# A change to a kernel

A Trainium2 kernel in raw Bass. Each change is traced through the code before it is run; then its result is given, and at the end why.

## The inputs

From the reference program:

~~~python
D_MODEL = 1024
BATCH = 1
SEQ = 512
DEPTH = 2
DEC_BATCH = 8
DEC_SEQ = 4
PAST_LEN = 2048
PAGE_SIZE = 128
MIX_WIDTH = D_MODEL
HEAD_DIM = 64
GLA_HEADS = 4
GLA_DV = (MIX_WIDTH // 2) // GLA_HEADS
GLA_DK = GLA_DV // 2
GLA_QK_W = GLA_HEADS * GLA_DK
GLA_V_W = GLA_HEADS * GLA_DV
GATE_RANK = 16
GATE_NORM = 16.0
GLA_CHUNK = 64
SWA_HEADS = (MIX_WIDTH - GLA_V_W) // HEAD_DIM
SWA_KV_HEADS = 2
SWA_GROUP = SWA_HEADS // SWA_KV_HEADS
SWA_Q_W = SWA_HEADS * HEAD_DIM
SWA_KV_W = SWA_KV_HEADS * HEAD_DIM
WINDOW = 128
ROT_DIM = HEAD_DIM // 4
ROPE_THETA = 500000.0
D_FF = 2816
EPS = 1e-6
IN_SPLITS = (GLA_QK_W, GLA_QK_W, GLA_V_W, GLA_V_W, GATE_RANK, SWA_Q_W, SWA_KV_W, SWA_KV_W)
IN_WIDTH = 2 * GLA_QK_W + 2 * GLA_V_W + GATE_RANK + SWA_Q_W + 2 * SWA_KV_W
kernel_name = 'hymba_gla_swa_macaron_step'
_drawn_inputs = setup_inputs
def setup_inputs(seed: int = 0) -> dict:
    key = jax.random.key(seed)
    ks = jax.random.split(key, 24)
    f32 = jnp.float32
    win_buf = min(WINDOW, PAST_LEN)
    def nrm(k, shape, scale):
        return jax.random.normal(k, shape, f32) * scale
    def gain(k, shape):
        return 1.0 + 0.02 * jax.random.normal(k, shape, f32)
    return {
        'x_prompt': nrm(ks[0], (BATCH, SEQ, D_MODEL), 1.0),
        'x_sample': nrm(ks[1], (DEC_BATCH, DEC_SEQ, D_MODEL), 1.0),
        'state_gla': nrm(ks[2], (DEPTH, DEC_BATCH, GLA_HEADS, GLA_DK, GLA_DV), 0.5),
        'cache_swa_k': nrm(ks[3], (DEPTH, DEC_BATCH, win_buf, SWA_KV_HEADS, HEAD_DIM), 1.0),
        'cache_swa_v': nrm(ks[4], (DEPTH, DEC_BATCH, win_buf, SWA_KV_HEADS, HEAD_DIM), 1.0),
        'norm_ffn1': gain(ks[5], (DEPTH, D_MODEL)),
        'w_ffn1_gu': nrm(ks[6], (DEPTH, D_MODEL, 2 * D_FF), D_MODEL ** -0.5),
        'w_ffn1_down': nrm(ks[7], (DEPTH, D_FF, D_MODEL), D_FF ** -0.5),
        'norm_mix': gain(ks[8], (DEPTH, D_MODEL)),
        'w_in': nrm(ks[9], (DEPTH, D_MODEL, IN_WIDTH), D_MODEL ** -0.5),
        'w_gate_up': nrm(ks[10], (DEPTH, GATE_RANK, GLA_QK_W), GATE_RANK ** -0.5),
        'b_gate': nrm(ks[11], (DEPTH, GLA_QK_W), 0.1),
        'gla_norm': gain(ks[12], (DEPTH, GLA_V_W)),
        'attn_sinks': nrm(ks[13], (DEPTH, SWA_HEADS), 0.5),
        'swa_norm': gain(ks[14], (DEPTH, SWA_Q_W)),
        'w_out': nrm(ks[15], (DEPTH, MIX_WIDTH, D_MODEL), MIX_WIDTH ** -0.5),
        'norm_ffn2': gain(ks[16], (DEPTH, D_MODEL)),
        'w_ffn2_gu': nrm(ks[17], (DEPTH, D_MODEL, 2 * D_FF), D_MODEL ** -0.5),
        'w_ffn2_down': nrm(ks[18], (DEPTH, D_FF, D_MODEL), D_FF ** -0.5),
        'norm_final': gain(ks[19], (D_MODEL,)),
    }
def setup_inputs(seed=0):
    import zlib
    import numpy as np
    out = dict(_drawn_inputs(seed))
    spreads = {}
    factors = {'norm_ffn1': 3.562,
     'gla_norm': 20.95,
     'attn_sinks': 4.601,
     'swa_norm': 12.931,
     'norm_ffn2': 6.334,
     'norm_final': 7.98}
    for name, (base, spread) in spreads.items():
        noise = np.random.default_rng([zlib.crc32(name.encode()), seed]).standard_normal(out[name].shape)
        drawn = base * np.exp(spread * noise) if base else spread * noise
        out[name] = __import__('jax').numpy.asarray(drawn.astype(out[name].dtype))
    for name, factor in factors.items():
        out[name] = (out[name] * factor).astype(out[name].dtype)
    return out
~~~

## The kernel

This version passes the check below. Parts that the changes do not touch are left out, as marked.

~~~python
from contextlib import ExitStack
import numpy as np
import concourse.bass as bass
from concourse import mybir
F32 = mybir.dt.float32
F32R = mybir.dt.float32r
I32 = mybir.dt.int32
ALU = mybir.AluOpType
ACT = mybir.ActivationFunctionType
AX_X = mybir.AxisListType.X
P = 128
D = 1024
DEPTH = 2
SEQ = 512
NB = 8
NT = 4
SAMP = NB * NT
T = SEQ + SAMP
TH = T // 2
KT = D // P
D_FF = 2816
FT = D_FF // P
# ... lines 23 to 31 left out
CH_GU = 2 * FT
CH_FFN = CH_GU + KT * DN_CH
# ... lines 34 to 38 left out
CH_MIX = CH_IN + KT
CH_LAYER = 2 * CH_FFN + CH_MIX
# ... lines 41 to 43 left out
PHASE = FT // 2
N1 = PHASE - PLAIN
ND = KT // 2
GU2 = N1 + ND
# ... lines 48 to 51 left out
WB = KH * P
# ... lines 53 to 65 left out
B_ORDER = ["n11", "n12", "n13", "n14", "T1", "n21", "n22", "n23", "n24", "T2", "T3", "T4"]
SLAB = {"B11": 0, "B12": 1, "T1": 2, "B21": 3, "B22": 4, "T3": 5, "T2": 0, "T4": 1}
GU_PAIR = [2, 0, 1, 0, 1, 2]
# ... lines 69 to 81 left out
def is_down(s):
    return N1 <= s < GU2 or s >= GU2 + PHASE
def tile_of(s):
    return PLAIN + s if s < N1 else PHASE + s - GU2
def place_of(f):
    g = f % PHASE
    if g < PLAIN:
        return "plain", g
    return ("left", "right")[(g - PLAIN) % 2], (g - PLAIN) // 2
def mixer_steps():
# ... lines 92 to 98 stand in the diff
            9: [("samp_q", 0)],
            10: [("gatef", 0)],
            11: [("gate", 0)],
# ... lines 102 to 121 left out
    values_first = [12, 14, 15]
    between = [("vtr", 0), ("vtr", 1), ("samp_s", 0)]
    steps = [("load", 0)]
# ... lines 125 to 131 stand in the diff
        if i in values_first:
            steps += values
        if name != "squares":
            steps.append(("evac", i))
        if u >= 0:
            if i not in values_first:
                steps += values
            steps += [x for x in mine if x in between]
            steps += [("score", u)] * (0 <= u < n)
            steps += [("ptr", u - 1)] * (0 <= u - 1 < n)
            steps += [x for x in mine if x[0] in ("rope", "samp_q", "gate", "decay", "keys")]
            steps += [("nrm", u)] * (0 <= u < n)
            mine = [x for x in mine if x not in steps]
        steps += mine
    return steps
def trunk(nc, xT, stream, gains, lparams, wa1, wa2, cos_t, sin_t, swa_mask, samp_mask, gla_mask,
          glas_mask, bmask, ident_d, s0_d, kc_d, vc_d, y_d, s_p_d, kv_p_d, s_s_d, k_s_d, v_s_d):
# ... lines 149 to 158 left out
    with ctx:
        big = plan["at"]
        plan["at"] += 4 * 7 * 2 * TH * 4 + FT * 2 * U
        rhs = [sb("rhs0", [P, KH, 2, 7, TH], F32R, at=big + 34 * U), sb("rhs1", [P, KH, 2, 7, TH], F32R, at=big)]
        act_c = [sb("act_c0", [P, NPAIR, 2, 7, TH], F32R, at=big),
                 sb("act_c1", [P, NPAIR, 2, 7, TH], F32R, at=big + 34 * U)]
# ... lines 165 to 167 left out
        hs = [h_end, h_mid]
# ... lines 169 to 195 left out
        lp = sb("lp", [P, 52])
# ... lines 197 to 260 left out
        ps = ctx.enter_context(nc.psum_tensor("ps", [P, 8, 512], F32))
# ... lines 262 to 281 left out
        def banks(s, first, count, step=1):
# ... lines 283 to 310 left out
        def qd_data(hh):
            rows = slice(hh * HD, (hh + 1) * HD)
            step = SAMP + NT
            first = qd[hh][rows, :, 0:(NB - 1) * step].rearrange("p h (b n) -> p h b n", n=step)[:, :, :, 0:NT]
# ... lines 315 to 325 left out
        def sem(name):
            return ctx.enter_context(nc.semaphore(name))
# ... lines 328 to 354 left out
        rs_spread = sem("rs_spread")
# ... lines 356 to 363 left out
        b_step = sem("b_step")
# ... lines 365 to 372 left out
        norm_summed = sem("norm_summed")
        norm_root = sem("norm_root")
        rs_copied = sem("rs_copied")
# ... lines 376 to 381 stand in the diff
        x_kept = sem("x_kept")
        rs_ready = sem("rs_ready")
        lp_loaded = sem("lp_loaded")
# ... lines 385 to 388 left out
        y_ready = sem("y_ready")
        y_stored = sem("y_stored")
# ... lines 391 to 404 left out
        first, last = m[m_names[0]].num, m[m_names[-1]].num
        m_range = range(min(first, last), max(first, last) + 1)
# ... lines 407 to 421 left out
        def is_final(l, half):
            return half == 1 and l + 1 == DEPTH
        def part_count(l, half, t, hf):
            return ((2 * l + half) * KT + t) * 2 + hf + 1
# ... lines 426 to 434 left out
        def _(sp):
            def whole(l, p, c):
                n = l * PL_LAYER + p
                if n >= RAW:
                    sp.wait_ge(lo_ready, n + 1 - RAW)
                sp.dma_start(w_raw[:, p % RAW, :], stream[l * CH_LAYER + c]).then_inc(raw_loaded[p % RAW], 16)
            def block(l, half, s, name):
                part = 0 if name in ("A11", "A21") else WB
                src = l * CH_LAYER + half * (CH_FFN + CH_MIX) + (name[1] == "2")
                src += CH_GU + 3 * down_before(0, 0, s) if is_down(s) else 2 * tile_of(s)
                done = blk_loaded[name + "ab"[s % 2] if name == "A22" else name]
                sp.dma_start(source(name, s, l), stream[src, :, part:part + WB]).then_inc(done, 16)
            def after_sum(n, name):
                sp.wait_ge(sum_made, n * 4 + SUMS.index(name) + 1)
            def after_low(n, name):
                sp.wait_ge(pool_low, n * 5 + POOL_LOW.index(name) + 1)
            def unit_blocks(l, half, s):
                n = unit(l, half, s)
                if s == 0:
                    ch = l * PL_LAYER + half * PL_H1 + PL_GU
                    sp.wait_ge(lo_ready, ch - 1)
                    block(l, half, s, "A11")
                    block(l, half, s, "A12")
                    sp.wait_ge(lo_ready, ch)
# ... lines 459 to 472 left out
            def plain_block(l, half, s, i):
                d = down_before(l, half, s)
                src = l * CH_LAYER + half * (CH_FFN + CH_MIX) + CH_GU + 3 * down_before(0, 0, s) + 2
                sp.wait_ge(pl_low, 2 * d + i)
                sp.dma_start(pl_raw[:, :], stream[src, :, i * PB:(i + 1) * PB]).then_inc(pl_loaded, 16)
            def ffn_half(l, half):
                pb, cb = half * PL_H1, half * (CH_FFN + CH_MIX)
                for p in range(1 if l == half == 0 else 0 if half else 2, PL_GU):
                    whole(l, pb + p, cb + p)
# ... lines 482 to 489 left out
                if not half or l + 1 < DEPTH:
                    src = l * CH_LAYER + (CH_LAYER if half else CH_FFN)
                    after_sum(n, "S4")
                    after_low(n, "A12")
                    sp.dma_start(w_raw[:, 0, :], stream[src]).then_inc(raw_loaded[0], 16)
                    after_sum(n, "S3")
                    after_low(n, "A22")
                    sp.dma_start(w_raw[:, 1, :], stream[src + 1]).then_inc(raw_loaded[1], 16)
                plain_block(l, half, NU - 1, 1)
            whole(0, 0, 0)
            for n in range(X_ACT, KT):
                sp.dma_start(x[:, n, :], xT[:, n, :]).then_inc(x_loaded[n], 16)
            sp.dma_start(ident[:, :], ident_d).then_inc(start_loaded, 16)
            sp.dma_start(bm[:, :], bmask).then_inc(start_loaded, 16)
            for l in range(DEPTH):
                ffn_half(l, 0)
# ... lines 506 to 515 stand in the diff
            pool.memset(ones[:, :], 1.0).then_inc(ones_set, 1)
            def low(l, p):
                pool.wait_ge(hi_ready, l * PL_LAYER + p + 1)
# ... lines 519 to 529 left out
            def plain_low(l, half, s, i):
                pool.wait_ge(pl_high, 2 * down_before(l, half, s) + i + 1)
                if first_down(s):
                    f = tile_of(s - 1)
                    if i == 0:
                        pool.wait_ge(a_made, tiles(l, half, f) + 1)
                    else:
                        pool.wait_ge(c_step, pairs(l, half, f) * 4 + 4)
                pool.tensor_tensor(pl_lo[i][:, :], pl_raw[:, :], pl_hi[i][:, :].bitcast(F32),
                                   ALU.subtract).then_inc(pl_low, 1)
# ... lines 540 to 575 left out
            def add_square(l, p, n):
# ... lines 577 to 580 left out
                else:
                    pool.wait_ge(part_sq, part_count(l, p // 2, n, 1))
# ... lines 583 to 589 left out
            def scale_s0():
                pool.wait_ge(m["go_done"], 1)
                for i in range(2):
                    part = s0[:, 4 * i:4 * i + 4, :, :]
# ... lines 594 to 631 left out
        def _(pe):
# ... lines 633 to 680 left out
            def final_sum():
# ... lines 682 to 685 left out
                for hf in range(2):
                    pe.wait_ge(part_sq, part_count(DEPTH - 1, 1, KT - 1, hf))
# ... lines 688 to 690 left out
            def final_spread():
                pe.wait_ge(rs_ready, DEPTH * 3 + 1)
                for j in range(4):
                    ins = quarter_spread(j)
                    if j % 2:
                        ins.then_inc(rs_spread, 1)
            def norm_spread(phase):
# ... lines 698 to 700 left out
                ins.then_inc(rs_spread, 1)
# ... lines 702 to 712 left out
            def plain_product(s, i, at, hf):
                for k in range(PLAIN):
                    for w, side in ((pl_hi[i], 0), (pl_lo[i], 0), (pl_hi[i], 1)):
                        ins = pe.matmul(bank(s, at), w[:, k * P:(k + 1) * P], act_p[:, k, side, hf * TH:(hf + 1) * TH],
# ... lines 717 to 723 left out
            def banks_free(l, half, s, op):
                if s == 0 and op == "A11":
                    pe.wait_ge(gate_scaled, (2 * l + half + 1) * PLAIN)
                    pe.wait_ge(act_ready, plains(l, half, PLAIN - 1))
                elif s == 1 and op == "A11":
                    pe.wait_ge(act_ready, plains(l, half, PLAIN - 1) + 1)
# ... lines 730 to 735 stand in the diff
                    f = tile_of(s - 2)
                    kind, _ = place_of(f)
                    if kind == "plain" and op == "A11":
# ... lines 739 to 751 left out
            def window(l, half, s):
                n, d = unit(l, half, s), down_before(l, half, s)
                if first_down(s):
                    pe.wait_ge(act_ready, plains(l, half, tile_of(s - 1) // PHASE * PHASE + PLAIN - 1) + 1)
# ... lines 756 to 761 left out
                for op in OPS:
# ... lines 763 to 769 left out
                    elif op == "S4":
                        pe.wait_ge(w_made, n + 1)
                    elif op == "S3":
# ... lines 773 to 778 stand in the diff
                        pe.wait_ge(top_silu, gu_before(l, half, s) + 1)
                    if first_down(s) and op in OPS[0:3]:
                        act_wait(l, half, s, op, NPAIR - 1)
# ... lines 782 to 798 left out
            def ffn_half(l, half):
# ... lines 800 to 805 left out
                for q in range(PL_GU):
# ... lines 807 to 810 left out
                    dst, slot = pair(GU_PAIR[q]), ring_slot(l, half * PL_H1 + q)
# ... lines 812 to 854 left out
            def mixer(l):
                ch = l * PL_LAYER + PL_MIX
                stage = l * 3 + 1
                for pos, (step, i) in enumerate(STEPS):
                    if step == "in":
# ... lines 860 to 864 left out
                        dst = pair(job_pair(i))
# ... lines 866 to 899 left out
                    elif step == "vstr":
                        pe.wait_ge(m["in_used"], JOBS.index("vS") + 1)
                        pe.wait_ge(rs_copied, l * 3 + 2)
                        for tb in range(5):
                            w = P if tb < 4 else SAMP
                            dst = ps[0:w, 6, tb * P:(tb + 1) * P] if tb < 4 else ps[0:w, 7, 0:P]
# ... lines 906 to 962 left out
                    elif step == "samp_t":
                        pe.wait_ge(m["normed"], len(UNITS) + 1)
                        pe.wait_ge(m["attn_out"], len(UNITS))
                        src = s_tile(0)
# ... lines 967 to 1143 left out
        def _(act):
            def high_part(l, p, freed=None):
                act.wait_ge(raw_loaded[p % RAW], l * (PL_LAYER // RAW * 16) + (p // RAW + 1) * 16)
                if freed is None:
                    act.wait_ge(chunk_done, l * PL_LAYER + p + 1 - RING)
                else:
                    act.wait_ge(prod_done, freed)
                act.activation(w_hi[:, ring_slot(l, p), :], w_raw[:, p % RAW, :], ACT.Copy).then_inc(hi_ready, 1)
            def square(l, n):
                act.wait_ge(x_ready, x_count(l, n))
                act.activation(h_mid[:, 0, n, :], pair((n + 2) % 4), ACT.Copy,
                               scale=lp[:, LG + KT + n:LG + KT + n + 1])
                if n >= 3:
                    act.wait_ge(sq_added, (l * 3 + 1) * (KT - 2) + n - 2)
                dst = ssum[:, :] if n == 0 else sq_buf[:, n % 2, :]
                act.activation(halves(dst), pair((n + 2) % 4), ACT.Square).then_inc(sq_made, 1)
                act.activation(halves(x[:, n, :]), pair((n + 2) % 4), ACT.Copy).then_inc(x_kept, 1)
            def out_part(l, half, s, i):
                t, hf, at = ((0, 0, 0), (0, 1, 2), (1, 0, 0), (1, 1, 1))[i]
                n, p = 2 * (s - GU2 - PHASE) + t, half * 2
                part = slice(hf * TH, (hf + 1) * TH)
                act.wait_ge(x_out, down_before(l, half, s) * 4 + i + 1)
# ... lines 1166 to 1172 stand in the diff
                act.activation(dst, src, ACT.Square).then_inc(part_sq, 1)
                if not is_final(l, half):
                    act.activation(x[:, n, part], src, ACT.Copy).then_inc(part_kept, 1)
            def root(phase):
                act.wait_ge(norm_summed, phase + 1)
                act.activation(nrt, ps[:, 6, 0:QT], ACT.Sqrt, bias=eps[:, :], scale=1.0 / D).then_inc(norm_root, 1)
            def rs_copy(phase):
                act.wait_ge(rs_spread, phase + 1)
                act.activation(halves(rs[:, :]), pair(3), ACT.Copy).then_inc(rs_copied, 1)
            def unit_high(l, half, s, op):
# ... lines 1183 to 1195 left out
                act.activation(operand(w_hi, j, l), source(op, s, l), ACT.Copy).then_inc(op_high, 1)
            def plain_high(l, half, s, i):
# ... lines 1198 to 1201 left out
                act.activation(pl_hi[i][:, :], pl_raw[:, :], ACT.Copy).then_inc(pl_high, 1)
            def act_part(l, half, f, src):
                act.wait_ge(a_made, tiles(l, half, f) + 1)
                act.activation(halves(act_p[:, f % PHASE, 0, :]), src, ACT.Copy).then_inc(act_high, 1)
            def left_part(l, half, s):
# ... lines 1207 to 1211 left out
                act.activation(b12_buf, bank(s, 1), ACT.Copy).then_inc(c_kept, 1)
                act.activation(act_c[half][:, j, 0, 0, :], bank(s, 0), ACT.Copy).then_inc(c_high, 1)
            def left_side(l, half, s):
# ... lines 1215 to 1217 left out
                act.activation(act_c[half][:, j, 0, 6, :], t1_buf, ACT.Copy).then_inc(c_high, 1)
            def right_part(l, half, s, i):
                f = tile_of(s)
                n, j = pairs(l, half, f), place_of(f)[1]
                if i == 0:
                    act.wait_ge(c_step, n * 4 + 2)
                    act.activation(act_c[half][:, j, 0, 3, :], t2_buf[:, :], ACT.Copy).then_inc(c_high, 1)
                    act.activation(act_c[half][:, j, 0, 1:3, :], banks(s, 0, 2), ACT.Copy).then_inc(c_high, 1)
                else:
                    act.wait_ge(c_step, n * 4 + 4)
                    act.activation(act_c[half][:, j, 0, 4:6, :], banks(s, 1, 2), ACT.Copy).then_inc(c_high, 1)
            def stage(l, half, s):
                n = unit(l, half, s)
                act.wait_ge(blk_loaded["A22" + "ab"[s % 2]], pair_loads(l, half, s))
                if s == 0:
                    act.wait_ge(b_step, (2 * l + half) * len(B_ORDER) + B_ORDER.index("n24") + 1)
                else:
                    act.wait_ge(dve_low, n * 2 - 1)
                act.activation(ps[:, 6, 0:WB], source("A22", s, l), ACT.Copy).then_inc(staged, 1)
# ... lines 1237 to 1239 left out
                act.activation(ps[:, 7, 0:WB], source("A11", s, l), ACT.Copy).then_inc(staged, 1)
# ... lines 1241 to 1245 left out
            def rhs_high(l, half, right):
                made = {"B11": "n14", "B21": "n24", "B22": "n24"}.get(right, right)
                act.wait_ge(b_step, (2 * l + half) * len(B_ORDER) + B_ORDER.index(made) + 1)
                act.activation(rhs[half][:, :, 0, RHS.index(right), :], b_tmp[half][:, SLAB[right], :, :],
                               ACT.Copy).then_inc(b_high, 1)
            def silu_top(l, half, s):
                act.wait_ge(prod_done, unit(l, half, s) * 7 + 4)
                act.wait_ge(a_made, tiles(l, half, tile_of(s)))
                act.activation(g_buf[:, 0, 0:TH], bank(s, 0), ACT.Silu).then_inc(top_silu, 1)
            def window(l, half, s):
# ... lines 1256 to 1284 left out
                act.activation(scratch(half, s)[0], bank(s, 0), ACT.Copy).then_inc(copied, 1)
# ... lines 1286 to 1303 left out
                if s >= GU2 + PHASE:
                    if s == GU2 + PHASE:
# ... lines 1306 to 1310 left out
                if not is_down(s):
                    act.wait_ge(t_made, n + 1)
                    act.activation(g_buf[:, 0, TH:T], g_buf[:, 0, TH:T], ACT.Silu).then_inc(silu_done, 1)
                elif s >= GU2 + PHASE:
# ... lines 1315 to 1318 left out
                next_chunk(3, 7)
            def ffn_half(l, half):
                pb = half * PL_H1
# ... lines 1322 to 1327 stand in the diff
                rs_copy(l * 3 + half * 2)
                if first:
                    first_high(3)
                plain_silu(l, half, 0)
# ... lines 1332 to 1341 stand in the diff
                rhs_high(l, half, "B21")
                rhs_high(l, half, "B22")
                stage(l, half, 0)
# ... lines 1345 to 1356 left out
                if is_final(l, half):
# ... lines 1358 to 1360 left out
            def mixer(l):
                c0 = PL_MIX
                steps = [0]
                def link(ins):
                    steps[0] += 1
                    ins.then_inc(m["a_step"], 1)
                    act.wait_ge(m["a_step"], steps[0])
                for pos, (step, i) in enumerate(STEPS):
# ... lines 1369 to 1392 left out
                    elif step == "vstr":
                        act.wait_ge(m["vst_done"], 1)
                        act.activation(vs_tok[:, 0:4, :], ps[:, 6, :].rearrange("p (b n) -> p b n", b=4),
                                       ACT.Copy).then_inc(m["vst_out"], 1)
                        act.activation(vs_tok[0:SAMP, 4, :], ps[0:SAMP, 7, 0:P],
                                       ACT.Copy).then_inc(m["vst_out"], 1)
# ... lines 1399 to 1408 left out
                    elif step == "ptr":
# ... lines 1410 to 1413 left out
                        act.activation(p_t[:, 0:1024].rearrange("p (a n) -> p a n", a=4)[:, :, o:256],
                                       ps[:, 6:8, :].rearrange("p b n -> p (b n)")
                                       .rearrange("p (a n) -> p a n", a=4)[:, :, o:256],
                                       ACT.Copy).then_inc(m["pt_out"], 1)
                    elif step == "samp_t":
                        act.wait_ge(m["st_done"], 1)
                        act.wait_ge(m["pv_done"], len(UNITS))
                        act.activation(p_t[:, 0:256], ps[:, 6, 0:256], ACT.Copy).then_inc(m["st_out"], 1)
                        act.activation(p_t[0:SAMP, 256:512], ps[0:SAMP, 6, 256:512],
                                       ACT.Copy).then_inc(m["st_out"], 1)
# ... lines 1424 to 1448 left out
                    elif step == "kltr":
# ... lines 1450 to 1454 left out
                        else:
                            act.activation(klT[:, 4, :], ps[:, 4, 0:2 * P],
                                           ACT.Copy).then_inc(m["kl_out"], 1)
                    elif step == "fourfold":
# ... lines 1459 to 1465 left out
                        act.activation(sq_buf[:, 1, 0:4 * P].rearrange("p (h q t) -> p h q t", h=4, q=4),
                                       vG[:, :, SEQ:T].unsqueeze(2).to_broadcast([P, 4, 4, SAMP]),
                                       ACT.Copy).then_inc(m["fourfold"], 1)
# ... lines 1469 to 1478 left out
                    elif step == "ssq":
                        act.wait_ge(m["so_out"], 1)
                        act.activation(sq_tile(i), qS[:, i, :], ACT.Square).then_inc(m["ssq"], 1)
                    elif step == "s_norm":
                        act.wait_ge(m["ssum_done"], 1)
                        act.activation(halves(sq_tile(0)), pair(job_pair(JOBS.index("squares"))), ACT.Sqrt,
                                       bias=eps[:, :], scale=1.0 / (4 * P)).then_inc(m["s_root"], 1)
                    elif step == "smix":
                        act.wait_ge(m["mix_made"], i + 1)
                        act.activation(mixed(i)[0], qS[:, i, :], ACT.Copy).then_inc(m["mix_high"], 1)
                    elif step == "gmix":
                        out, cols = gla_out(i)
                        act.wait_ge(m["gmix_made"], i + 1)
                        act.activation(mixG_hi[:, :, cols], out, ACT.Copy).then_inc(m["gmix_high"], 1)
                    elif step == "o":
# ... lines 1494 to 1502 left out
                        act.activation(q, q, ACT.Sqrt, bias=eps[:, :], scale=1.0 / P).then_inc(m["o_root"], 1)
                    elif step == "gs_o":
# ... lines 1505 to 1508 left out
                        act.activation(rt[:, 0:1], rt[:, 0:1], ACT.Sqrt, bias=eps[:, :],
                                       scale=1.0 / P).then_inc(m["go_root"], 1)
# ... lines 1511 to 1519 left out
                for n in range(KT):
                    square(l, n)
                    if n % 2:
                        high_part(l, c0 + CH_IN + 4 + n // 2 + RING)
# ... lines 1524 to 1529 left out
            def first_high(q):
                act.wait_ge(raw_loaded[q % RAW], (q // RAW + 1) * 16)
                act.activation(w_hi[:, q, :], w_raw[:, q % RAW, :], ACT.Copy).then_inc(hi_ready, 1)
            first_high(0)
            act.wait_ge(lp_loaded, 16)
            for n in range(KT):
                act.wait_ge(x_loaded[n], 16)
                act.activation(h_end[:, 0, n, :], x[:, n, :], ACT.Copy,
                               scale=g_first[:, n:n + 1]).then_inc(h_high, 1)
            for n in range(KT):
                if n >= 4:
                    act.wait_ge(sq_folded, n - 2)
                act.activation(first_square(n), halves(x[:, n, :]), ACT.Square).then_inc(sq_ready, 1)
                if n == 3:
# ... lines 1544 to 1550 stand in the diff
                act.dma_start(lp[:, :], lparams[l]).then_inc(lp_loaded, 16)
                ffn_half(l, 0)
# ... lines 1553 to 1558 stand in the diff
                return [8 + i if i < 8 else i - 8 if i < 16 else i for i in range(32)]
            def first_low(n):
                dve.wait_ge(h_high, n + 1)
# ... lines 1562 to 1573 left out
            def low_h(l, n):
                g = LG + KT + n
                dve.wait_ge(x_kept, l * KT + n + 1)
                dve.scalar_tensor_tensor(out=halves(h_mid[:, 1, n, :]), in0=pair((n + 2) % 4), scalar=lp[:, g:g + 1],
                                         in1=halves(h_mid[:, 0, n, :].bitcast(F32)), op0=ALU.mult,
                                         op1=ALU.subtract).then_inc(h_ready, 1)
            def low_part_h(l, half, s, i):
                if s < GU2 + PHASE or is_final(l, half):
                    return
                t, hf, at = ((0, 0, 0), (0, 1, 2), (1, 0, 0), (1, 1, 1))[i]
                n = 2 * (s - GU2 - PHASE) + t
# ... lines 1585 to 1591 stand in the diff
            def unit_sum(l, half, s, name):
                n = unit(l, half, s)
                if name == "S1":
                    dve.wait_ge(blk_loaded["A21"], n * 16 + 16)
                    dve.wait_ge(staged, n * 2 + 1)
                    first, second = ps[:, 6, 0:WB], source("A21", s, l)
                elif name == "S3":
# ... lines 1599 to 1603 left out
                    first, second = ps[:, 7, 0:WB], source("A21", s, l)
                elif name == "S2":
                    dve.wait_ge(sum_made, n * 4 + SUMS.index("S3") + 1)
                    first, second = ps[:, 6, 0:WB], source("A11", s, l)
                else:
                    dve.wait_ge(blk_loaded["A12"], n * 16 + 16)
                    dve.wait_ge(sum_made, n * 4 + SUMS.index("S2") + 1)
                    first, second = ps[:, 7, 0:WB], source("A12", s, l)
                dve.tensor_tensor(source(name, s, l), first, second, ALU.add).then_inc(sum_made, 1)
# ... lines 1613 to 1618 left out
            def plain_gate(l, half, f):
                dve.wait_ge(chunk_done, l * PL_LAYER + half * PL_H1 + 2 * f + 1)
                if f:
                    dve.wait_ge(a_made, tiles(l, half, f))
                dve.tensor_tensor(halves(g_buf[:, 0, :]), pair(GU_PAIR[2 * f]), halves(rs[:, :]),
                                  ALU.mult).then_inc(gate_scaled, 1)
# ... lines 1625 to 1634 left out
            def act_low(l, half, f, src):
                hi, lo = act_p[:, f % PHASE, 0, :], act_p[:, f % PHASE, 1, :]
                dve.wait_ge(act_high, plains(l, half, f) + 1)
                dve.tensor_tensor(halves(lo), src, halves(hi.bitcast(F32)), ALU.subtract).then_inc(act_ready, 1)
            def plain_low(l, half, f):
                act_low(l, half, f, pair(GU_PAIR[2 * f + 1]))
            def combine(l, half, s, name):
                n = pairs(l, half, tile_of(s))
                if name == "T1":
# ... lines 1644 to 1647 left out
                    out, first, second, op = t1_buf, bank(s, 0), b12_buf, ALU.subtract
                elif name == "T2":
                    if n:
                        dve.wait_ge(t_low, 2 * n)
                    out, first, second, op = t2_buf[:, :], bank(s, 1), t1_buf, ALU.add
                elif name == "T4":
                    dve.wait_ge(c_ready, n * 3 + 2)
                    out, first, second, op = bank(s, 2), bank(s, 0), t2_buf[:, :], ALU.subtract
                else:
                    dve.wait_ge(c_ready, n * 3 + 2)
                    out, first, second, op = bank(s, 1), b12_buf, bank(s, 1), ALU.subtract
                dve.tensor_tensor(out, first, second, op).then_inc(c_step, 1)
# ... lines 1660 to 1664 left out
            def right_low(l, half, s, i):
                n, j = pairs(l, half, tile_of(s)), place_of(tile_of(s))[1]
                dve.wait_ge(c_high, n * 5 + (4, 5)[i])
                part = slice(1, 3) if i == 0 else slice(4, 6)
                dve.tensor_tensor(act_c[half][:, j, 1, part, :], banks(s, i, 2),
                                  act_c[half][:, j, 0, part, :].bitcast(F32), ALU.subtract).then_inc(c_ready, 1)
            def rhs_part(l, half, name):
                b = b_tmp[half]
                n = (2 * l + half) * len(B_ORDER)
                lows = (2 * l + half) * len(DVE_SETS)
                gain = lp[:, LG1:LG1 + KT] if half == 0 else lp[:, LG + KT:LG + 2 * KT]
                if name[0] == "n":
                    k = int(name[2]) - 1 + (KH if name[1] == "2" else 0)
                    at = 3 if name[1] == "2" else 0
                    dve.scalar_tensor_tensor(out=b[:, at:at + 2, k % KH, :], in0=halves(x[:, k, :]),
                                             scalar=gain[:, k:k + 1], in1=pair(3), op0=ALU.mult,
                                             op1=ALU.mult).then_inc(b_step, 1)
                    return
                before = {"T1": "n14", "T2": "n24", "T3": "T2", "T4": "T3"}[name]
                dve.wait_ge(b_step, n + B_ORDER.index(before) + 1)
                if name == "T2":
                    dve.wait_ge(b_ready, lows + 1)
                first, second, op = {"T1": ("B11", "B12", ALU.subtract), "T2": ("B22", "T1", ALU.add),
                                     "T3": ("B12", "B22", ALU.subtract), "T4": ("B21", "T2", ALU.subtract)}[name]
                dve.tensor_tensor(b[:, SLAB[name], :, :], b[:, SLAB[first], :, :], b[:, SLAB[second], :, :],
                                  op).then_inc(b_step, 1)
# ... lines 1691 to 1729 left out
            def add_out(l, half, s, n, hf, at):
                part = x[:, n, hf * TH:(hf + 1) * TH]
# ... lines 1732 to 1749 left out
            def window(l, half, s):
# ... lines 1751 to 1822 left out
                else:
# ... lines 1824 to 1826 left out
                    dve.tensor_tensor(g_buf[:, 0, TH:T], bank(s, 2), scratch(half, s)[2],
                                      ALU.subtract).then_inc(t_made, 1)
                    make_u3(l, half, s)
                    make_right(l, half, s)
            def ffn_half(l, half):
# ... lines 1832 to 1841 stand in the diff
                    rhs_part(l, half, name)
                plain_low(l, half, 0)
                for name in B_ORDER[2:4] if first else ():
                    rhs_part(l, half, name)
                rhs_part(l, half, "T1")
                rhs_low(l, half, "B11")
                plain_gate(l, half, 1)
                for name in B_ORDER[5:10]:
                    rhs_part(l, half, name)
# ... lines 1851 to 1860 stand in the diff
                for s in range(NU):
                    window(l, half, s)
                drain(l, half, NU - 1)
                low_part_h(l, half, NU - 1, 3)
            def mixer(l):
                cb = l * PL_LAYER + PL_MIX
                steps = [0]
                def link(ins):
                    steps[0] += 1
                    ins.then_inc(m["v_step"], 1)
                    dve.wait_ge(m["v_step"], steps[0])
                def stats(u, src, mask, n, w, o, sink):
                    s = s_tile(u).rearrange("p (a n) -> p a n", a=n)[:, :, o:o + w]
                    dve.scalar_tensor_tensor(out=s, in0=src, scalar=HD ** -0.5,
# ... lines 1875 to 1880 left out
                    dve.tensor_tensor(q[:, 8:8 + n], q[:, 4:4 + n], lp[:, SK + sink:SK + sink + n],
# ... lines 1882 to 1899 left out
                for pos, (step, i) in enumerate(STEPS):
                    if step == "load":
                        link(dve.tensor_scalar(nsk[:, :], lp[:, SK:SK + 10], -1.0, None, ALU.mult))
                        link(dve.memset(qz[:, :], 0.0))
# ... lines 1904 to 1910 stand in the diff
                        link(dve.memset(ssum[:, SEQ:T].rearrange("p (c n) -> p c n", n=NT)[:, :, 0:1], 0.0))
# ... lines 1912 to 1917 stand in the diff
                            dve.tensor_tensor(halves(x[:, n, :]), src, halves(x[:, n, :]),
                                              ALU.add).then_inc(m["in_used"], 1)
                            continue
                        if name[0] == "z":
                            pr = int(name[1])
                            dve.wait_ge(m["in_done"], pr + 1)
                            dve.tensor_scalar(halves((t1, shuf)[pr][:, :]), src, lp[:, BG + pr:BG + pr + 1],
                                              None, ALU.add).then_inc(m["in_used"], 1)
                            continue
                        dst = {"kS": kS, "vS": vS, "a": aT}.get(name)
                        if dst is None:
                            t = {"kG": kG, "qG": qG, "vG": vG, "rG": rG, "qS": qS}[name[:2]]
                            dst = t[:, int(name[2]), :]
                        else:
                            dst = dst[:, :]
# ... lines 1933 to 1936 left out
                        dve.tensor_tensor(halves(dst), src, halves(rs[:, :]), ALU.mult)\
                           .then_inc(m["in_used"], 1)
                    elif step == "rope":
# ... lines 1940 to 1947 left out
                    elif step == "scale_a":
# ... lines 1949 to 1951 left out
                    elif step == "samp_q":
                        src = qS[:, :, SEQ:T].rearrange("p j (b t) -> p j b t", t=NT)
# ... lines 1954 to 1957 left out
                    elif step == "score":
# ... lines 1959 to 1965 left out
                        src = ps[:, 4:6, :].rearrange("p b n -> p (b n)").rearrange("p (a n) -> p a n", a=4)
# ... lines 1967 to 2050 left out
                    elif step == "gs_att":
# ... lines 2052 to 2054 left out
                        for hh in range(2):
                            link(dve.memset(qd[hh][:, :, :], 0.0))
                            rows = slice(hh * HD, (hh + 1) * HD)
                            first, last = qd_data(hh)
# ... lines 2059 to 2072 left out
                    elif step == "gs_kv":
                        dve.wait_ge(m["s0_scaled"], i + 1)
                        dve.wait_ge(m["gkv_done"], i + 1)
                        part = s0[:, 4 * i:4 * i + 4, :, :].rearrange("p b g n -> p b (g n)")
                        dve.tensor_tensor(part, ps[:, 4:8, 0:2 * P], part, ALU.add).then_inc(m["gkv_used"], 1)
# ... lines 2078 to 2145 left out
            def final_part(n, hf=None):
                g = LG + 2 * KT + n
                part, rows = (halves(x[:, n, :]), pair(3)) if hf is None else \
                    (x[:, n, hf * TH:(hf + 1) * TH], ps[:, 6 + hf, 0:TH])
# ... lines 2150 to 2157 stand in the diff
            for n in range(2, KT):
                final_part(n).then_inc(y_ready, 1)
def constants():
    half = HD // 8
# ... lines 2162 to 2178 left out
def weight_stream(w):
# ... lines 2180 to 2182 left out
    def down(a, dst):
        a = a.reshape(FT, P, KT, P).transpose(2, 1, 0, 3)
        for d in range(2 * ND):
            f0, n = d // ND * PHASE, d % ND * 2
            for i in range(2):
                for k in range(2):
                    blk = a[n + i][:, f0 + PLAIN + k:f0 + PHASE:2, :]
# ... lines 2190 to 2196 left out
        for half, n in enumerate(("1", "2")):
# ... lines 2198 to 2271 left out
~~~

## The check

Each version is built for the chip and then run in the instruction-level simulator with its race detector on. The run must end, and the outputs must be finite and agree with the reference within bounds. A version can fail by a data race, a semaphore race, a deadlock, NaN or inf, wrong values, a read of memory that it has not written, or a refusal by the build. The simulator fills memory that was never written with NaN and refuses most reads of bytes that still belong to an earlier tile.

## Change 1, to the kernel above

~~~diff
--- before.py
+++ after.py
@@ -92,7 +92,7 @@
     n = len(UNITS)
     slot = {0: [("rope", 0)],
             1: [("rope", 1)],
-            2: [("rope", 2), ("scan", 0), ("scale_a", 0)],
+            2: [("rope", 2), ("scale_a", 0)],
             3: [("vstr", 0)],
             6: [("rope", 3)],
             8: [("rope", 4)],
@@ -125,7 +125,7 @@
     for i, name in enumerate(JOBS):
         steps.append(("in", i))
         if i == 0:
-            steps.append(("norm", 0))
+            steps += [("norm", 0), ("scan", 0)]
         mine = slot.get(i, [])
         u = unit_slots.index(i) if i in unit_slots else -1
         values = [("pv", u - 2)] * (0 <= u - 2 < n)
@@ -376,6 +376,7 @@
         sq_made = sem("sq_made")
         sq_added = sem("sq_added")
         part_sq = sem("part_sq")
+        part_high = sem("part_high")
         part_kept = sem("part_kept")
         part_low = sem("part_low")
         b_side = sem("b_side")
@@ -506,10 +507,14 @@
                 for q in range(2, CH_MIX):
                     whole(l, PL_MIX + q, CH_FFN + q)
                 ffn_half(l, 1)
-            for n in range(KT):
-                sp.wait_ge(y_ready, n + 1)
+            for hf in range(2):
+                sp.wait_ge(y_ready, 2 * hf + 1)
+                sp.dma_start(y_d[:, 0, hf * TH:(hf + 1) * TH],
+                             x[:, 0, hf * TH:(hf + 1) * TH]).then_inc(y_stored, 16)
+            for n in range(2, KT, 2):
+                sp.wait_ge(y_ready, n + 3)
                 sp.dma_start(y_d[:, n, :], x[:, n, :]).then_inc(y_stored, 16)
-            sp.wait_ge(y_stored, KT * 16)
+            sp.wait_ge(y_stored, (KT + 2) * 16)
             sp.wait_ge(caches_moved, DEPTH * 32)
         @block.gpsimd
         def _(pool):
@@ -730,6 +735,7 @@
                 elif s >= 2 and is_down(s - 2):
                     if op == "A11" and s - 2 >= GU2 + PHASE and not is_final(l, half):
                         pe.wait_ge(part_low, part_count(l, half, 2 * (s - 2 - GU2 - PHASE) + 1, 1))
+                        pe.wait_ge(part_kept, part_count(l, half, 2 * (s - 2 - GU2 - PHASE) + 1, 1))
                     elif op == "A11":
                         pe.wait_ge(x_out, down_before(l, half, s - 1) * 4)
                 elif s >= 2:
@@ -773,6 +779,7 @@
                         pe.wait_ge(v_made, n + 1)
                     elif op == "A22" and s >= GU2 + PHASE and not is_final(l, half):
                         pe.wait_ge(part_low, part_count(l, half, 2 * (s - GU2 - PHASE), 0))
+                        pe.wait_ge(part_kept, part_count(l, half, 2 * (s - GU2 - PHASE), 0))
                     elif op == "A22" and is_down(s):
                         pe.wait_ge(x_out, 4 * d + 1)
                     elif op == "A22":
@@ -1166,7 +1173,8 @@
                 src = x[:, n, part] if is_final(l, half) else bank(s, at)
                 if not is_final(l, half):
                     g = LG + p * KT + n
-                    act.activation(hs[1 - half][:, 0, n, part], src, ACT.Copy, scale=lp[:, g:g + 1])
+                    act.activation(hs[1 - half][:, 0, n, part], src, ACT.Copy,
+                                   scale=lp[:, g:g + 1]).then_inc(part_high, 1)
                 if n >= 3:
                     act.wait_ge(sq_added, (l * 3 + p) * (KT - 2) + n - 2)
                 dst = ssum[:, part] if n == 0 else d_sq[half][:, n % 2, part]
@@ -1322,6 +1330,7 @@
                 root(l * 3 + half * 2)
                 first = l == half == 0
                 if first:
+                    first_high(2)
                     act.activation(ost[:, 1:2], eps[:, :], ACT.Silu)
                 else:
                     high_part(l, pb + 4)
@@ -1332,10 +1341,12 @@
                 if first:
                     plain_act(l, half, 0)
                     high_part(l, pb + 4)
-                high_part(l, pb + 5)
                 if not first:
+                    high_part(l, pb + 5)
                     plain_act(l, half, 0)
                 rhs_high(l, half, "B11")
+                if first:
+                    high_part(l, pb + 5)
                 rhs_high(l, half, "T1")
                 unit_high(l, half, 0, "A11")
                 plain_silu(l, half, 1)
@@ -1544,7 +1555,6 @@
                     first_high(1)
             act.wait_ge(eps_set, 1)
             act.activation(ost[:, 0:1], eps[:, :], ACT.Sqrt)
-            first_high(2)
             for l in range(DEPTH):
                 if l:
                     act.wait_ge(part_low, part_count(l - 1, 1, KT - 1, 1))
@@ -1553,6 +1563,13 @@
                 mixer(l)
                 ffn_half(l, 1)
             root(DEPTH * 3)
+            for hf in range(2):
+                act.wait_ge(y_ready, 2 * hf + 2)
+                act.dma_start(y_d[:, 1, hf * TH:(hf + 1) * TH],
+                              x[:, 1, hf * TH:(hf + 1) * TH]).then_inc(y_stored, 16)
+            for n in range(3, KT, 2):
+                act.wait_ge(y_ready, n + 3)
+                act.dma_start(y_d[:, n, :], x[:, n, :]).then_inc(y_stored, 16)
         @block.vector
         def _(dve):
             def rope_swap():
@@ -1585,7 +1602,7 @@
                 g = LG + half * 2 * KT + n
                 part = slice(hf * TH, (hf + 1) * TH)
                 h = hs[1 - half]
-                dve.wait_ge(part_kept, part_count(l, half, n, hf))
+                dve.wait_ge(part_high, part_count(l, half, n, hf))
                 dve.scalar_tensor_tensor(out=h[:, 1, n, part], in0=bank(s, at), scalar=lp[:, g:g + 1],
                                          in1=h[:, 0, n, part].bitcast(F32), op0=ALU.mult,
                                          op1=ALU.subtract).then_inc(part_low, 1)
@@ -1832,10 +1849,13 @@
                 scale_ready(l * 3 + half * 2)
                 if half == 0:
                     dve.wait_ge(lp_loaded, l * 16 + 32)
+                first = l == half == 0
+                if first:
+                    dve.wait_ge(rs_spread, 1)
+                    rhs_part(l, half, "n11")
                 dve.wait_ge(rs_copied, l * 3 + half * 2 + 1)
                 plain_gate(l, half, 0)
-                first = l == half == 0
-                for name in B_ORDER[0:1 if first else 3]:
+                for name in B_ORDER[0:0 if first else 3]:
                     rhs_part(l, half, name)
                 plain_up(l, half, 0)
                 for name in B_ORDER[1:2] if first else B_ORDER[3:4]:
@@ -1851,10 +1871,14 @@
                 plain_up(l, half, 1)
                 for name in SUMS:
                     unit_sum(l, half, 0, name)
+                if first:
+                    plain_low(l, half, 1)
+                    plain_gate(l, half, 2)
                 rhs_part(l, half, "T3")
                 rhs_part(l, half, "T4")
-                plain_low(l, half, 1)
-                plain_gate(l, half, 2)
+                if not first:
+                    plain_low(l, half, 1)
+                    plain_gate(l, half, 2)
                 unit_low(l, half, 0, "S1")
                 unit_low(l, half, 0, "S2")
                 rhs_low(l, half, "T2")
@@ -1904,7 +1928,6 @@
                         link(dve.memset(atts[:, :, :, :], 0.0))
                     elif step == "norm":
                         scale_ready(l * 3 + 1)
-                        dve.wait_ge(rs_copied, l * 3 + 2)
                     elif step == "scan":
                         link(dve.memset(ssum[:, :], 1.0))
                         link(dve.memset(ssum[:, 0:SEQ].rearrange("p (c n) -> p c n", n=CHUNK)[:, :, 0:1], 0.0))
@@ -1912,6 +1935,8 @@
                     elif step == "evac":
                         name = JOBS[i]
                         src = pair(job_pair(i))
+                        if i == 0:
+                            dve.wait_ge(rs_copied, l * 3 + 2)
                         if name[:3] == "out":
                             n = int(name[3])
                             out_done(0, n)
@@ -2150,8 +2175,8 @@
                 return dve.scalar_tensor_tensor(out=part, in0=part, scalar=lp[:, g:g + 1], in1=rows,
                                                 op0=ALU.mult, op1=ALU.mult)
             dve.wait_ge(rs_spread, DEPTH * 3 + 1)
-            final_part(0, 0)
-            final_part(1, 0)
+            final_part(0, 0).then_inc(y_ready, 1)
+            final_part(1, 0).then_inc(y_ready, 1)
             dve.wait_ge(rs_spread, DEPTH * 3 + 2)
             final_part(0, 1).then_inc(y_ready, 1)
             final_part(1, 1).then_inc(y_ready, 1)
~~~

### Trace

1. Hunks in order.
- `mixer_steps`: ("scan", 0) moves from slot 2 to directly after ("norm", 0); it touches `ssum`.
- New semaphore `part_high`.
- SP tail: y tiles 0, 2, 4, 6, with tile 0 in halves; `y_stored` target `(KT + 2) * 16`.
- PE `banks_free` and `window`: added waits on `part_kept`.
- ACT `out_part`: the first Copy now increments `part_high`.
- ACT `ffn_half`: `first_high(2)` arrives after `root`; `high_part(l, pb + 5)` goes after `rhs_high` "B11" when first.
- ACT start: `first_high(2)` leaves. ACT end: DMAs of y tiles 1, 3, 5, 7.
- DVE `low_part_h`: waits `part_high` instead of `part_kept`.
- DVE `ffn_half`: when first, waits `rs_spread` 1 and does "n11" before the `rs_copied` wait; `plain_low(1)` and `plain_gate(2)` precede T3 and T4.
- DVE mixer: the `rs_copied` wait moves from "norm" to the first "evac".
- DVE tail: `final_part(0, 0)` and `(1, 0)` now increment `y_ready`.

2. Output counts. `y_ready` goes 1 (tile 0 left), 2 (tile 1 left), 3 (tile 0 right), 4 (tile 1 right), then 5 to 10 for n = 2..7. SP waits 1 and 3, then n + 3 = 5, 7, 9. ACT waits 2 and 4, then 6, 8, 10. Every wait names its own producer, and all increments are DVE's. DMAs: SP 2 + 3, ACT 2 + 3, ten in all, 160 = (8 + 2) * 16. Only the full total is waited on, so mixing the queues in `y_stored` is harmless. ACT already issues DMAs (`lparams`), so the queue is legal. Closed.

3. Does ACT block the final scale by waiting on `y_ready`? `root(DEPTH * 3)` is issued before those waits, and the printed `final_spread` needs `rs_ready`, with no later ACT instruction shown. No cycle there.

4. Scan. Printed lines set `ssum` to 1.0, then 0.0 at chunk starts. An earlier user of `ssum` is the norm sum; "norm" stays in front with `scale_ready(l * 3 + 1)`, whose body is left out but which stands for the scale after that sum. The `link` semaphore `v_step` is counted inside DVE by `steps[0]`, so the shift renumbers consistently. The scan does not read `rs`; the first evac reads `rs`, and it still follows `dve.wait_ge(rs_copied, l * 3 + 2)` under `if i == 0`. Closed on the printed lines.

5. `first_high(2)` after `root(0)`. `root` waits `norm_summed` 1. Does PE need chunk 2 before making that sum? PE lines 800 to 810 are left out, and so is most of Pool's order. The printed code only shows that `first_high(3)` already stood after `rs_copy(0)`, so the spread precedes product 3. Nothing printed closes a cycle, nor proves one.

6. `high_part(pb + 5)` after "B11". `rhs_high` "B11" waits "n14". DVE's n12 to n14 stand behind `plain_up(0)` and `plain_low(0)`, and `plain_act(0)` is issued on ACT before the B11 wait when first. Chunk 5 is the up side of f = 2, not needed for those. `hi_ready` order remains 4, then 5. No cycle.

7. `plain_low(1)` before T3 and T4. It waits `act_high` for f = 1. The matching ACT copy lies in left-out lines 1345 to 1356; if a T3 or T4 `rhs_high` came first there it would block, which the printed lines do not show.

8. `part_high`. In the new order ACT does, on `src = bank(s, at)`: Copy with scale into `hs` (increments `part_high`), Square into `ssum` or `d_sq`, and Copy into `x` (increments `part_kept`). DVE waits `part_high` at `part_count(...)` and then reads `in0=bank(s, at)` and `h[:, 0, n, part]`. The count is right: one increment per part, in the order of `part_count`, with final parts skipped only in the last half. The value of `h` hi is complete.

9. What separates ACT's two remaining reads from DVE's read? For l = 0, half = 0, n = 0, hf = 0: `part_high` reaches 1; DVE starts reading `bank(s, 0)`, all 128 partitions; ACT starts Square on the same bank. Before the change `dve.wait_ge(part_kept, ...)` held DVE until ACT's last read. Now no wait orders them. The Trainium skill's PSUM page states that two engines on one bank and quadrant at once collide, ScalarE read with VectorE read included, and that colliding readers get wrong data. This recurs for all eight n, both halves of the columns, in three FFN halves.

10. Same question for the first "n11". `rs_copy(0)` on ACT waits `rs_spread` 1 and reads `pair(3)`. DVE now waits `rs_spread` 1 as well and reads `in1=pair(3)`. Both are released by the same PE increment, and the old `rs_copied` wait follows n11. Banks 6 and 7 are therefore read by both engines with no order. The operand is legal for DVE, with one PSUM tensor input. This place is met first in the run.

11. Do PE overwrites stay ordered? Unit to unit, A11 and A22 now wait both `part_low` and `part_kept`. With A22 the count is `part_count(l, half, 2 * (s - GU2 - PHASE), 0)`, covering part 0, the same as `part_low`. For the last unit, though, `part_low` no longer implies that ACT's Square and Copy of the last part have ended. PE's first writes of the following stage are in left-out lines; whether they rely on `part_low` alone cannot be seen.

12. lp reload: ACT waits the final `part_low` of the previous layer, whose DVE reads of `lp` are what matter; ACT's own read is behind `part_high`, before it. Closed.

13. Weighing. The counts and the output path hold, and no deadlock is shown. What stands is two places where ACT and DVE read one PSUM bank without order, n11 against `rs_copy` first, then `low_part_h` against Square and Copy. The values read are stable, so an ordinary race check on writes alone would let them through; a bank-conflict check would not. The forecast is a PSUM bank conflict, met first at n11, with real doubt whether read against read is reported.

Verdict before the run: it fails with a data race (chance of passing: 48 in 100).

### Result

The version failed with a data race.

~~~text
PsumBankConflict: PSUM bank conflict (core 0): Activation READ(ps) and the earlier DVE READ(ps) both use PSUM bank 6, partitions 0-31, and nothing orders them: the earlier instruction is DVE instruction #18 and engine Activation is only synchronized with DVE instructions through #17.
Prior Instruction I-25587 : DVE TensorScalarPtr wait:S[rs_spread]>=1 out=[dt.float32@b_tmp0_56_set:[[6528, 128], [1088, 2], [1, 272]]] in=[dt.float32@x_66_set:[[4352, 128], [1, 544]], dt.float32@lp_85_set+44:[[52, 128], [1, 1]], dt.float32@ps_set+3072:[[4096, 128], [512, 2], [1, 272]]] op0=AluOpType.mult reverse0=False op1=AluOpType.mult reverse1=False apply_transpose=False is_tensor_scalar_addr=False is_scalar_tensor_tensor=True is_tensor_tensor_scan=False negate_second_output=False  update:S[b_step]++1
Current Instruction I-20245 : ACT Activation wait:S[rs_spread]>=1 out=[dt.float32@rs_77_set:[[544, 128], [1, 544]]] in=[dt.float32@ps_set+3072:[[4096, 128], [512, 2], [1, 272]], 0, 1, 0] func=ActivationFunctionType.Copy  update:S[rs_copied]++1
~~~

## Trying a fix

Step 10 found it: DVE instruction #18 is "n11", Activation's read is `rs_copy(0)`, both released by `rs_spread` 1 onto bank 6; Activation needs `b_step` 1. Step 9's twin needs mending too: after `part_high`, `out_part` must read `x`, not the bank.

~~~diff
--- before.py
+++ after.py
@@ -1171,7 +1171,9 @@
                 part = slice(hf * TH, (hf + 1) * TH)
                 act.wait_ge(x_out, down_before(l, half, s) * 4 + i + 1)
-                src = x[:, n, part] if is_final(l, half) else bank(s, at)
+                src = x[:, n, part]
                 if not is_final(l, half):
                     g = LG + p * KT + n
+                    act.activation(src, bank(s, at), ACT.Copy).then_inc(part_kept, 1)
+                    act.wait_ge(part_kept, part_count(l, half, n, hf))
                     act.activation(hs[1 - half][:, 0, n, part], src, ACT.Copy,
                                    scale=lp[:, g:g + 1]).then_inc(part_high, 1)
@@ -1180,6 +1182,4 @@
                 dst = ssum[:, part] if n == 0 else d_sq[half][:, n % 2, part]
                 act.activation(dst, src, ACT.Square).then_inc(part_sq, 1)
-                if not is_final(l, half):
-                    act.activation(x[:, n, part], src, ACT.Copy).then_inc(part_kept, 1)
             def root(phase):
                 act.wait_ge(norm_summed, phase + 1)
@@ -1187,4 +1187,6 @@
             def rs_copy(phase):
                 act.wait_ge(rs_spread, phase + 1)
+                if phase == 0:
+                    act.wait_ge(b_step, 1)
                 act.activation(halves(rs[:, :]), pair(3), ACT.Copy).then_inc(rs_copied, 1)
             def unit_high(l, half, s, op):
~~~

"n11" does not wait for `rs_copied`, so `b_step` 1 closes no cycle. Each part's bank is now read by ACT once, before `part_high`; Square and the scaled copy read the exact fp32 copy in `x`, while DVE reads the bank. Counts stay one per part. The new risk is the earlier write of `x`, likely covered by `x_out`, and left-out waits that relied on Square preceding `part_low`. Passing is more likely than not. Chance of passing: 77 in 100.

The patched version passed the check.

The pass confirms that the two bank reads at "n11" were the reported fault; no run tested the `out_part` hunks alone, and the patched version was not run on a chip. The patch cures the fault. It gives up the overlap of `rs_copy(0)` with "n11" and makes the scaled copy wait for `x`. The forecast's risk over Square and `part_low` is not new: in the failing version `part_high` already precedes Square. That `x_out` covers the earlier write of `x` rests on the left-out body of `add_out`; the passing run reported no race there.

## Why change 1 failed

Two engines need an order between them on one PSUM bank and quadrant even when both only read; the check enforces this, as the message shows, and the Trainium skill's PSUM page says that such reads collide. Before the change, the `rs_copied` wait stood before "n11", and `part_kept`, on ACT's last bank read, stood before DVE's read in `low_part_h`.

A run on a chip could be harmed where the reads overlap in time: the page records `PSUM_COLLISION`, status 1004 and wrong data.

The trace in hindsight. Step 10 decided it. Step 9's conflict is real by the page's rule, but the failing run stopped before reaching it.

Step 6 is false in "n12 to n14 stand behind `plain_up(0)` and `plain_low(0)`": n12, from `B_ORDER[1:2]`, precedes `plain_low`; only n13 and n14 follow both. Its conclusion holds.

Step 4's "the first evac reads `rs`" is a guess, as `JOBS` is not printed. Steps 5, 7 and 11 rested on left-out lines.

The result settles step 13's doubt: read against read is reported. The patched version keeps the reorderings of steps 5 and 7 and passes, so neither deadlocks in that run. Step 11's doubt about the bank stays open for the failing version; in the patched one ACT's only bank read of a part in `out_part` precedes `part_high`, so `part_low` implies its end.

To carry over. When a change moves a PSUM read ahead of a wait on another engine's completion, list the other engine's reads and writes of the same banks that the moved read can now overlap: on trn2 two unordered reads by ScalarE and VectorE of one bank and quadrant can collide, although neither writes.
